# A change to a kernel

A Trainium2 kernel in raw Bass. Each change is traced through the code before it is run; then its result is given, and at the end why.

## The inputs

From the reference program:

~~~python
D_MODEL = 1024
BATCH = 1
SEQ = 2048
DEPTH = 1
DEC_BATCH = 8
DEC_SEQ = 16
PAST_LEN = 4096
CHUNK = 64
POOL_WINDOWS = (2, 4, 8, 16)
POOL_PAST = max(POOL_WINDOWS) - 1
POOL_WIDTH = D_MODEL // 4
POOL_GROUP = POOL_WIDTH // len(POOL_WINDOWS)
CONV_WIDTH = 3 * D_MODEL // 8
CONV_K = 31
SCONV_WIDTH = D_MODEL - POOL_WIDTH - CONV_WIDTH
SCONV_K = 3
MIX_WIDTH = POOL_WIDTH + CONV_WIDTH + SCONV_WIDTH
IN_WIDTH = POOL_WIDTH + 2 * CONV_WIDTH + 3 * SCONV_WIDTH
D_FF = -(-8 * D_MODEL // (3 * 256)) * 256
EPS = 1e-6
kernel_name = 'hybrid_pool_conv_streaming_step'
_drawn_inputs = setup_inputs
def setup_inputs(seed: int = 0) -> dict:
    key = jax.random.key(seed)
    ks = jax.random.split(key, 25)
    f32 = jnp.float32
    def nrm(k, shape, s):
        return jax.random.normal(k, shape, f32) * s
    D = D_MODEL
    return {
        'x_prompt': nrm(ks[0], (BATCH, SEQ, D), 1.0),
        'x_sample': nrm(ks[1], (DEC_BATCH, DEC_SEQ, D), 1.0),
        'c_prompt': nrm(ks[2], (BATCH, D), 1.0),
        'c_sample': nrm(ks[3], (DEC_BATCH, D), 1.0),
        'state_pool': nrm(ks[4], (DEPTH, DEC_BATCH, POOL_PAST, POOL_WIDTH), 1.0),
        'state_conv': nrm(ks[5], (DEPTH, DEC_BATCH, CONV_K - 1, CONV_WIDTH), 0.5),
        'state_sconv': nrm(ks[6], (DEPTH, DEC_BATCH, SCONV_K - 1, SCONV_WIDTH), 1.0),
        'w_ada': nrm(ks[7], (DEPTH, D, 6 * D), 0.5 * D ** -0.5),
        'b_ada': nrm(ks[8], (DEPTH, 6 * D), 0.02),
        'g_pre_mix': 1.0 + nrm(ks[9], (DEPTH, D), 0.05),
        'g_post_mix': 1.0 + nrm(ks[10], (DEPTH, D), 0.05),
        'g_pre_ffn': 1.0 + nrm(ks[11], (DEPTH, D), 0.05),
        'g_post_ffn': 1.0 + nrm(ks[12], (DEPTH, D), 0.05),
        'w_in': nrm(ks[13], (DEPTH, D, IN_WIDTH), D ** -0.5),
        'w_pool': nrm(ks[14], (DEPTH, len(POOL_WINDOWS), POOL_GROUP, POOL_GROUP), POOL_GROUP ** -0.5),
        's_pool': 1.0 + nrm(ks[15], (DEPTH, POOL_WIDTH), 0.05),
        'w_dw': nrm(ks[16], (DEPTH, CONV_K, CONV_WIDTH), CONV_K ** -0.5),
        'b_dw': nrm(ks[17], (DEPTH, CONV_WIDTH), 0.02),
        'ln_g': 1.0 + nrm(ks[18], (DEPTH, CONV_WIDTH), 0.05),
        'ln_b': nrm(ks[19], (DEPTH, CONV_WIDTH), 0.02),
        'w_sc': nrm(ks[20], (DEPTH, SCONV_K, SCONV_WIDTH), SCONV_K ** -0.5),
        'w_out': nrm(ks[21], (DEPTH, MIX_WIDTH, D), MIX_WIDTH ** -0.5),
        'w_gate': nrm(ks[22], (DEPTH, D, D_FF), D ** -0.5),
        'w_up': nrm(ks[23], (DEPTH, D, D_FF), D ** -0.5),
        'w_down': nrm(ks[24], (DEPTH, D_FF, D), D_FF ** -0.5),
    }
def setup_inputs(seed=0):
    import zlib
    import numpy as np
    out = dict(_drawn_inputs(seed))
    spreads = {}
    factors = {'g_post_mix': 3.474,
     'g_pre_ffn': 2.9,
     'g_post_ffn': 4.042,
     's_pool': 7.748,
     'b_dw': 8.0,
     'ln_g': 7.315,
     'ln_b': 37.401}
    for name, (base, spread) in spreads.items():
        noise = np.random.default_rng([zlib.crc32(name.encode()), seed]).standard_normal(out[name].shape)
        drawn = base * np.exp(spread * noise) if base else spread * noise
        out[name] = __import__('jax').numpy.asarray(drawn.astype(out[name].dtype))
    for name, factor in factors.items():
        out[name] = (out[name] * factor).astype(out[name].dtype)
    return out
~~~

## The kernel

This version passes the check below. Parts that the changes do not touch are left out, as marked.

~~~python
from contextlib import ExitStack
import concourse.bass as bass
from concourse import mybir
F32 = mybir.dt.float32
F32R = mybir.dt.float32r
BF16 = mybir.dt.bfloat16
ALU = mybir.AluOpType
ACT = mybir.ActivationFunctionType
P = 128
D = 1024
KD = D // P
T_SAMPLE, T_PROMPT = 128, 2048
SEQS, STEPS = 8, 16
TILES = (T_SAMPLE + T_PROMPT) // P
TB = 3
NT = [2, 3, 3, 3, 3, 3]
NB = len(NT)
T0 = [sum(NT[:b]) for b in range(NB)]
# ... lines 19 to 23 left out
ROWS = 1 + SEQS
C_PAD, STRIPS = 32, 4
BIAS = C_PAD * (STRIPS - 1) + ROWS
MOD_K = BIAS + 1
WINDOWS = (2, 4, 8, 16)
PAST = max(WINDOWS) - 1
NPOOL, NCONV, NSC = 2, 3, 3
TAPS, STAPS = 31, 3
HIST, SHIST = TAPS - 1, STAPS - 1
NMIX = NPOOL + NCONV + NSC
FF = 2816
WSUM = 512
NF = FF // P
ORDER = [("a", 0), ("g", 0), ("a", 1), ("g", 1), ("a", 2), ("g", 2), ("h", 0), ("c", 0), ("b", 0),
         ("h", 1), ("c", 1), ("b", 1), ("h", 2), ("c", 2), ("b", 2), ("x", 0), ("x", 1)]
NIN = len(ORDER)
# ... lines 40 to 46 left out
RING = 6
G_RING = 3
# ... lines 49 to 58 left out
STREAM = [("in", 0, j_) for j_ in range(NIN)]
# ... lines 60 to 74 left out
UNIT = {key: n for n, key in enumerate(STREAM)}
NORMS = [("M", 0), ("M", 1), ("F", 0)]
RES = [("mix", 0)]
for c_ in range(1, NB):
    if c_ + 1 < NB:
        NORMS.append(("M", c_ + 1))
    NORMS.append(("F", c_))
    RES += [("mix", c_), ("ffn", c_ - 1)]
# ... lines 83 to 94 stand in the diff
E_ONES, E_SELP, E_SELS, E_CNT = 0, P, 2 * P, 3 * P
E_FOLD = E_CNT + NPOOL * PAST
E_END = E_FOLD + ROWS
# ... lines 98 to 101 left out
        self.sem, self.n = sem, 0
# ... lines 103 to 106 left out
def norm(kind, b):
    return NORMS.index((kind, b))
def tiles_before_norm(q):
    return sum(NT[b] for _, b in NORMS[:q])
def loads_before_norm(q):
    return sum(NT[b] for kind, b in NORMS[:q] if kind == "M")
def tiles_before_res(r):
    return sum(NT[b] for _, b in RES[:r])
def tile_order(r):
# ... lines 116 to 122 stand in the diff
    return tiles_before_res(r + 1)
def evac_count(b, j):
    return NIN * b + j + 1
# ... lines 126 to 129 left out
def build(nc, x_all, c_all, consts, consts_a, cols, gpost, b_ada, w_ada, w_mix, w_pool, w_gu, w_dn,
# ... lines 131 to 133 left out
    with ctx:
        def sb(name, shape, dt=F32, scope=ctx, align=ALIGN):
            return scope.enter_context(nc.sbuf_tensor(name, shape, dt, align_bytes=align))
        def sem(name):
            return ctx.enter_context(nc.semaphore(name))
# ... lines 139 to 156 left out
        gate1 = sb("gate1", [P, D])
        gate2 = sb("gate2", [P, D])
        gate2_first = sb("gate2_first", [P, D])
        h_f = sb("h_f", [P, 2, N])
        xt = sb("xt", [P, TB, D])
        xr = sb("xr", [P, TB, D])
# ... lines 163 to 166 left out
        rstd_m = sb("rstd_m", [P, TB])
# ... lines 168 to 172 left out
        with ExitStack() as under:
# ... lines 174 to 181 left out
            gate1_first = sb("gate1_first", [P, D], scope=under)
# ... lines 183 to 188 left out
        ps = ctx.enter_context(nc.psum_tensor("ps", [P, 8, 512], F32))
# ... lines 190 to 204 left out
        res_landed = sem("res_landed")
        stored = sem("stored")
# ... lines 207 to 215 left out
        gates_made = sem("gates_made")
        w_hi = sem("w_hi")
        w_lo = sem("w_lo")
        w_used = sem("w_used")
# ... lines 220 to 222 left out
        t_full = sem("t_full")
# ... lines 224 to 227 left out
        evac_done = sem("evac_done")
# ... lines 229 to 241 left out
        y_lo_ready = sem("y_lo_ready")
        mix_ssq = sem("mix_ssq")
        mix_rstd = sem("mix_rstd")
# ... lines 245 to 250 stand in the diff
        g_lo_ready = sem("g_lo_ready")
        act_step = sem("act_step")
        vec_step = sem("vec_step")
# ... lines 254 to 256 left out
        y_v = y_all.rearrange("(n p) d -> p n d", p=P)
# ... lines 258 to 267 left out
        def y_low(i):
            kind, j = Y[i]
            return y_pr[:, SLOT[kind] + j, :]
        def y_high(i):
            if Y[i][0] == "g":
                return y_ws[:, Y[i][1], 0:N]
            kind, j = HIGH[Y[i]]
            return y_pr[:, SLOT[kind] + j, :]
        def sum_bank(r, t):
            return 0 if r == RES.index(("mix", NB - 1)) and t == 0 else 2 + 2 * t
# ... lines 278 to 283 stand in the diff
        def h_float(q, k):
            if NORMS[q][1] == 0:
                return (h_wait if q else h_first)[:, k, :]
# ... lines 287 to 291 left out
        def _(sp):
# ... lines 293 to 301 left out
            def load(*key):
                n = UNIT[key]
                if n >= RING:
                    sp.wait_ge(w_used, n - RING + 1)
# ... lines 306 to 308 left out
            def load_x(b):
                for t in range(NT[b]):
                    sp.dma_start(xt[:, t, :], x_v[:, T0[b] + t, :]).then_inc(x_landed, 16)
            def load_res(src, b):
                for t in range(NT[b]):
                    sp.dma_start(xr[:, t, :], src[:, T0[b] + t, :]).then_inc(res_landed, 16)
            def store(dst, kind, b):
                sp.wait_ge(res_tiles, res_all(RES.index((kind, b))))
                sp.dma_start(dst[:, T0[b]:T0[b] + NT[b], :], xr[:, 0:NT[b], :]).then_inc(stored, 16)
            def wait_stored(kind, b):
                sp.wait_ge(stored, 16 * (RES.index((kind, b)) + 1))
# ... lines 320 to 334 left out
            for j in range(NIN):
# ... lines 336 to 343 left out
                if j == 8:
                    sp.wait_ge(t_full, KD)
# ... lines 346 to 377 left out
            for c in range(NB):
                for k in range(NMIX):
                    load("out", c, k)
                    if c == 0 and k == 1:
                        sp.wait_ge(four_used, len(FOURS))
                        for i, dst in enumerate((gate1, gate2)):
                            sp.dma_start(dst[:, :], gpost[i:i + 1, :].to_broadcast([P, D])).then_inc(gpost_landed, 16)
                        load_res(x_v, 0)
                if c + 1 < NB:
                    for j in range(0 if c else EARLY, NIN):
# ... lines 388 to 392 left out
                        if j == 15 and c:
                            wait_stored("mix", c)
                            sp.wait_ge(xn_ready, norm("F", c) + 1)
                            load_res(x1_v, c - 1)
                if c:
                    for k in range(NF):
# ... lines 399 to 401 left out
                        if c == NB - 1 and k == 14:
                            wait_stored("mix", c)
                            sp.wait_ge(xn_ready, norm("F", c) + 1)
                            load_res(x1_v, c - 1)
                for m in range(NF):
                    for i in range(2):
                        load("gu", c, m, i)
                    if m == 4 and c + 2 < NB:
                        sp.wait_ge(t_full, KD * (norm("F", c) + 1))
                        if c:
                            sp.wait_ge(res_tiles, res_all(RES.index(("ffn", c - 1))))
# ... lines 413 to 415 left out
                    if m == 9:
                        if c:
                            wait_stored("ffn", c - 1)
                        else:
                            wait_stored("mix", 0)
                            sp.wait_ge(xn_ready, norm("F", 0) + 1)
                        load_res(*((x_v, c + 1) if c + 1 < NB else (x1_v, c)))
                    if m == 15 and c == NB - 2:
                        store_states(True)
# ... lines 425 to 435 stand in the diff
                return nc.tensor.matmul(out, lhsT, rhs, start=start, stop=stop, skip_group_check=True)
            def wait_split(n):
                pe.wait_ge(w_lo, splits(n))
            def ada_group(g):
                pe.wait_ge(pre_landed[g], 16 * STRIPS)
                for k in range(KD):
                    strip = C_PAD * (k % STRIPS)
                    out = ps[strip:strip + C_PAD, 2 + g, :].rearrange("p (a n) -> p a n", a=STRIPS)
                    last = nc.tensor.matmul(out, c_s[:, k, :], pre[:, STRIPS * g:STRIPS * g + STRIPS, k * P:(k + 1) * P],
                                            start=k < STRIPS, stop=k >= STRIPS, tile_position=(0, strip),
                                            skip_group_check=True)
                last.then_inc(pre_used, 1)
            def ada_units(f):
# ... lines 449 to 453 left out
                for h in range(2):
                    for i in range(STRIPS):
                        strip = C_PAD * i
                        last = nc.tensor.matmul(ps[strip:strip + C_PAD, 2 + 2 * ADA_PAIR[g] + h, :], c_s[:, k0 + i, :],
                                                four_place(f, i)[:, 512 * h:512 * h + 512], start=k0 == 0,
                                                stop=k0 + STRIPS == KD, tile_position=(0, strip), skip_group_check=True)
                last.then_inc(four_used, 1)
            def ada_columns(bank, ks):
                for i in range(2):
                    for n, k in enumerate(ks):
                        o = (i * len(ks) + n) * ROWS
                        last = mm(ps[:, bank, o:o + ROWS], mod[:, i, k * P:(k + 1) * P],
                                  con_a[0:MOD_K, E_FOLD:E_FOLD + ROWS], True, True)
                last.then_inc(cols_full, 1)
# ... lines 468 to 472 left out
            def gate_rows(i):
                e, row = E_SELP if i % 2 else E_SELS, PART_ROW[5 if i >= 2 else 2]
                pe.wait_ge(ada_read, PART_READ[5 if i >= 2 else 2])
                if i:
                    pe.wait_ge(gates_made, i)
                else:
                    pe.wait_ge(mod_ready, 2 * GROUPS + 2)
                for h in range(2):
                    last = mm(ps[:, 6 + h, :], con_a[0:MOD_K, e:e + P], mod[:, row, 512 * h:512 * h + 512], True, True)
                last.then_inc(gates_full, 1)
            def transposes(q, k):
                if k == 0:
                    pe.wait_ge(xn_ready, q + 1)
                if q == norm("F", 0) and k < 2:
                    pe.wait_ge(mix_read, res_all(0))
                if k >= 2:
                    pe.wait_ge(t_read, KD * q + k - 1)
# ... lines 490 to 496 stand in the diff
                    if wait_h:
                        pe.wait_ge(h_lo_ready, KD * q + k + 1)
# ... lines 499 to 504 stand in the diff
                pe.wait_ge(evac_done, evac_count(0, j - 2))
                pe.wait_ge(w_landed[n % RING], landed(n))
                for k in range(KD):
                    last = mm(ps[:, j % 2, 0:NT[0] * P], chan(raw[:, n % RING, :])[:, k, :], h_first[:, k, :],
                              k == 0, k == KD - 1)
# ... lines 510 to 516 stand in the diff
                elif b == 1:
                    pe.wait_ge(t_read, KD * (q + 1))
# ... lines 519 to 525 stand in the diff
                        s, c, bank = n % RING, slice(t * P, (t + 1) * P), sum_bank(r, t)
                        if first and before is not None:
                            before(t)
                        if t == tiles[0]:
                            pe.wait_ge(parts, count)
                            wait_split(n)
                        for st, mv, one, two in ((high, whi, first, False), (high, wlo, False, False),
                                                 (low, whi, False, end)):
                            for h in range(2):
                                w = slice(512 * h, 512 * h + 512)
# ... lines 536 to 542 stand in the diff
                def before(t):
                    if r and t < NT[RES[r - 1][1]]:
                        pe.wait_ge(mix_read, res_tile(r - 1, t))
                    if c == 0:
                        pe.wait_ge(*((stage_read, stage(0, 1 + 2 * t)) if t < 2 else (gates_made, 2)))
                    if c and t == TB - 1:
                        pe.wait_ge(silu_ready, ff_count(c - 1, NF - 1))
                        pe.wait_ge(g_ready, ff_count(c - 1, NF - 1))
# ... lines 551 to 557 stand in the diff
                for k in ks:
                    at = NF * b + k
                    units.append((UNIT["dn", b, k], g_hi[:, at % G_RING, :], g_lo[:, at % G_RING, :], k == 0, k == NF - 1,
                                  g_lo_ready, at + 1))
                def before(t):
                    if t < NT[RES[r - 1][1]] and sum_bank(r - 1, t) == sum_bank(r, t):
                        pe.wait_ge(mix_read, res_tile(r - 1, t))
                    if t == TB - 1:
                        pe.wait_ge(silu_ready, ff_count(b, NF - 1))
                        pe.wait_ge(g_ready, ff_count(b, NF - 1))
                by_rows(r, tile_order(r) if b == NB - 1 else range(NT[b]), units, before)
            def gate_up(b, m):
                q, w = norm("F", b), NT[b] * P
                for i in range(2):
                    n = UNIT["gu", b, m, i]
# ... lines 573 to 579 stand in the diff
                        pe.wait_ge(mix_read, res_tile(RES.index(("ffn", b - 1)), NT[b - 1] - 1) if b else res_all(0))
                    wait_split(n)
                    by_columns(n, ps[:, gu_bank(m, i), 0:w], q, w, m == 0 and i == 0)
            def statistics(b, i):
                w = NT[b] * P
                out = ps[:, 2 + i, 0:w]
                if i < NPOOL:
# ... lines 587 to 590 left out
                    last = mm(out, w_pl[:, i, :], pslot("g", i)[:, 0:w], True, True)
                elif b and i == 2:
                    pe.wait_ge(z_summed, b)
                    last = mm(out, ones, pslot("g", 2)[:, 0:w], True, True)
                elif b:
                    pe.wait_ge(zsq_summed, b)
                    last = mm(out, ones, pslot("b", 0)[:, 0:w], True, True)
                elif i == 2:
                    pe.wait_ge(z_ready, NCONV * (b + 1))
                    for j in range(NCONV):
                        last = mm(out, ones, pslot("a", j)[:, 0:w], j == 0, j == NCONV - 1)
                else:
                    pe.wait_ge(zsq_ready, NCONV * (b + 1))
                    for j in range(NCONV):
                        last = mm(out, ones, pslot("b", j)[:, 0:w], j == 0, j == NCONV - 1)
                last.then_inc(stage_full, 1)
# ... lines 607 to 624 left out
            pe.wait_ge(evac_done, evac_count(0, NIN - 1))
# ... lines 626 to 644 left out
            for c in range(NB):
# ... lines 646 to 653 left out
                if c + 1 < NB:
                    for j in range(0 if c else EARLY, NIN):
# ... lines 656 to 659 left out
                        elif c == 0 and j == EARLY + 5:
                            gate_rows(3)
                        if c == 0:
                            for ch in F_AFTER.get(j, ()):
# ... lines 664 to 673 stand in the diff
                                pe.wait_ge(evac_done, evac_count(c + 1, NIN - 1))
                            transposes(norm("F", c), ch)
                for m in range(NF):
                    if c + 1 < NB and m == STATS_AT[c]:
# ... lines 678 to 684 stand in the diff
                down(NB - 1, [k])
            down(NB - 1, range(NF - G_RING, NF))
        @block.scalar
        def _(act):
# ... lines 689 to 692 left out
                nc.scalar.activation(whi[:, s, :], raw[:, s, :], ACT.Copy).then_inc(w_hi, 1)
            def ahead(*key):
# ... lines 695 to 701 stand in the diff
                        act.wait_ge(x_landed, 16 * (loads_before_norm(q) + NT[b]))
                    src = xt[:, t, :]
# ... lines 704 to 710 stand in the diff
                    .then_inc(x_ssq, 1)
            def x_normalise(q, t):
                kind, b = NORMS[q]
                if t == 0:
                    act.wait_ge(x_rstd, q + 1)
                    if kind == "F":
                        act.wait_ge(t_full, KD * q)
                src = xt if kind == "M" else xr
                i = nc.scalar.activation(xt[:, t, :], src[:, t, :], ACT.Copy, scale=rstd_x[:, t:t + 1])
                if t == NT[b] - 1:
# ... lines 721 to 729 stand in the diff
                        act.wait_ge(mix_ssq, tiles_before_res(r) + i)
                    nc.scalar.activation(junk[:, :], bank_pair(sum_bank(r, t)), ACT.Square, scale=D ** -0.5,
                                         accum_out=ssq_m[:, t:t + 1]).then_inc(mix_ssq, 1)
            def modulate(q, k):
                kind, b = NORMS[q]
                ph, w, c0 = int(kind == "F"), NT[b] * P, P if b == 0 else 0
# ... lines 736 to 739 left out
                act.wait_ge(t_full, KD * q + k + 1)
                if KD * q + k >= 2 and q != norm("F", 0):
# ... lines 742 to 744 left out
                nc.scalar.activation(h_float(q, k)[:, c0:w], ps[:, t_bank(q, k), c0:w], ACT.Identity,
                                     scale=shsc[:, 2 * ph + 1, k, 0:1], bias=shsc[:, 2 * ph, k, 0:1])\
                    .then_inc(t_read, 1)
# ... lines 748 to 753 stand in the diff
                w = NT[b] * P
                act.wait_ge(w_used, UNIT["in", b, j] + 1)
                src = ps[:, in_bank(b, j), 0:w]
# ... lines 757 to 759 left out
                elif b == 0:
# ... lines 761 to 766 left out
                i.then_inc(evac_done, 1)
# ... lines 768 to 777 left out
            def centred_squares(b):
                w = NT[b] * P
                for j in range(NCONV):
                    act.wait_ge(zc_ready, NCONV * b + j + 1)
                    nc.scalar.activation(pslot("b", j)[:, 0:w], pslot("a", j)[:, 0:w], ACT.Square).then_inc(zsq_ready, 1)
# ... lines 783 to 792 left out
            def y_split(b, i):
# ... lines 794 to 802 left out
                nc.scalar.activation(y_high(i)[:, 0:w], pslot(kind, c)[:, 0:w], ACT.Copy).then_inc(y_hi_ready, 1)
# ... lines 804 to 812 left out
            def hidden_high(b, k):
                at = NF * b + k
                act.wait_ge(g_ready, at + 1)
                if at >= G_RING:
                    b0, k0 = divmod(at - G_RING, NF)
                    act.wait_ge(w_used, UNIT["dn", b0, k0] + 1)
                w = NT[b] * P
                nc.scalar.activation(g_hi[:, at % G_RING, 0:w], g_f[:, k, 0:w], ACT.Copy).then_inc(g_hi_ready, 1)
# ... lines 821 to 827 left out
            def ada_out(g):
                act.wait_ge(four_used, FOURS.index(2 * g + 1) + 1)
# ... lines 830 to 865 left out
            for j in range(3):
                ahead("in", 1, j)
# ... lines 868 to 871 left out
            for c in range(NPOOL):
                pooled_out(0, c)
# ... lines 874 to 882 stand in the diff
            conformer_out(0)
            ahead("in", 1, 5)
            evacuate(1, 5)
            for c in range(NB):
                for k in range(NMIX):
                    ahead("out", c, k)
                    if 0 < c < NB - 1:
                        for ch in CHUNKS_AFTER.get(k, []):
                            modulate(norm("M", c + 1), ch)
                            h_split(norm("M", c + 1), ch)
                    elif c and k >= NMIX - G_RING:
                        hidden_high(c - 1, k - (NMIX - G_RING))
                if c + 1 < NB:
                    j0 = 0 if c else EARLY
                    for j in range(j0, NIN):
# ... lines 898 to 903 stand in the diff
                                modulate(norm("F", 0), ch)
                        if j == j0 + 3:
                            for t in range(NT[c]):
                                x_square(norm("F", c), t)
                        if j == j0 + 5:
                            for t in range(NT[c]):
# ... lines 910 to 929 stand in the diff
                        if k >= 6 and k % 2 == 0 and ch < KD:
                            modulate(norm("F", c), ch)
                            h_split(norm("F", c), ch)
                for m in range(NF):
                    if c and m == 0:
                        mix_squares("ffn", c - 1)
                    for i in range(2):
                        ahead("gu", c, m, i)
                    act.wait_ge(w_used, UNIT["gu", c, m, 0] + 1)
# ... lines 939 to 946 left out
                    if c + 2 < NB and m == 11:
                        for t in range(NT[c + 2]):
                            x_normalise(norm("M", c + 2), t)
                    if c + 1 < NB:
                        s = STATS_AT[c]
                        if m == s:
                            for i in range(NPOOL):
                                pooled_out(c + 1, i)
                            mean_out(c + 1)
                            for i in range(NY1):
# ... lines 957 to 965 stand in the diff
            for k in range(NF):
                if k + 4 < NF:
                    ahead("dn", NB - 1, k)
                if k + 2 < NF:
                    hidden_high(NB - 1, k + 2)
            mix_squares("ffn", NB - 1)
        @block.gpsimd
        def _(pool):
# ... lines 974 to 983 left out
            def x_rstds(kind, b):
                q = norm(kind, b)
                pool.wait_ge(x_ssq, tiles_before_norm(q + 1))
                rstd(ssq_x, rstd_x, 0, NT[b], x_rstd)
# ... lines 988 to 993 stand in the diff
                    for i, t in enumerate(order[1:]):
                        pool.wait_ge(mix_ssq, tiles_before_res(r) + i + 2)
                        rstd(ssq_m, rstd_m, t, t + 1, mix_rstd)
                else:
                    pool.wait_ge(mix_ssq, res_all(r))
                    lo, hi = min(order[1:]), max(order[1:])
                    if hi - lo == len(order) - 2:
# ... lines 1001 to 1018 left out
        def _(dve):
# ... lines 1020 to 1023 left out
            tt = nc.vector.tensor_tensor
            stt = nc.vector.scalar_tensor_tensor
            def seqs(ap):
                return ap.rearrange("p (s t) -> p s t", s=SEQS)
            def low(n):
                s = n % RING
                dve.wait_ge(w_hi, splits(n))
                tt(wlo[:, s, :], raw[:, s, :], whi[:, s, :].bitcast(F32), ALU.subtract).then_inc(w_lo, 1)
            def ahead(*key):
                n = UNIT[key] + LEAD
                if n < TOTAL and not whole(n):
                    low(n)
            def columns(i, bank, ks):
# ... lines 1037 to 1041 left out
                stt(shsc[:, 2 * i + 1, at, :], src[:, 1, :, :], 1.0,
                    col[:, g0:g0 + n].unsqueeze(2).to_broadcast([P, n, ROWS]), ALU.add, ALU.mult).then_inc(mod_ready, 1)
            def gate(i, bank):
                dve.wait_ge(gates_full, i + 1)
                src = ps[:, bank:bank + 2, :].rearrange("p a n -> p (a n)")
                dst, by = ((gate1_first, gate1), (gate1, gate1), (gate2_first, gate2), (gate2, gate2))[i]
                tt(dst[:, :], src, by[:, :], ALU.mult).then_inc(gates_made, 1)
            def modulate_samples(q, k):
# ... lines 1050 to 1052 left out
                dve.wait_ge(t_full, KD * q + k + 1)
# ... lines 1054 to 1060 left out
            def h_rest(q, k):
                w = NT[NORMS[q][1]] * P
                dve.wait_ge(h_hi_ready, KD * q + k + 1)
                tt(h_lo[:, k, 0:w], h_float(q, k)[:, 0:w], h_hi[:, k, 0:w].bitcast(F32), ALU.subtract)\
                    .then_inc(h_lo_ready, 1)
            def hidden_low(b, k):
                at, w = NF * b + k, NT[b] * P
# ... lines 1068 to 1095 stand in the diff
                w = NT[b] * P
                np_ = w - c0
                pc = slice(c0, w)
                def raw_in(kind, j):
                    if b == 1 and (kind, j) in ORDER[:EARLY]:
                        return early[:, ORDER.index((kind, j)), :]
# ... lines 1102 to 1112 left out
                def glu(j):
                    dve.wait_ge(evac_done, evac_count(b, ORDER.index(("g", j))))
# ... lines 1115 to 1125 left out
                def tap(j, k, at):
# ... lines 1127 to 1129 left out
                    elif k == TAPS - 1:
                        z = tokens("a", j)
                        if b == 1:
                            dve.wait_ge(w_used, UNIT["out", 0, NMIX - 1] + 1)
# ... lines 1134 to 1144 left out
                def short_conv(j):
                    dve.wait_ge(evac_done, evac_count(b, ORDER.index(("b", j))))
# ... lines 1147 to 1163 left out
                    tt(h, c, g, ALU.mult).then_inc(yc_ready, 1)
# ... lines 1165 to 1184 left out
                def pooling(c):
                    dve.wait_ge(evac_done, evac_count(b, ORDER.index(("x", c))))
# ... lines 1187 to 1266 left out
            def add_three(b, kind, into, done):
# ... lines 1268 to 1270 left out
                tt(into, into, x2, ALU.add).then_inc(done, 1)
            def sum_z(b):
                dve.wait_ge(z_ready, NCONV * (b + 1))
                dve.wait_ge(evac_done, evac_count(b, NIN - 1))
# ... lines 1275 to 1278 left out
            def centre(b):
                w = NT[b] * P
                dve.wait_ge(stage_read, stage(b, 2))
                for j in range(NCONV):
                    z = pslot("a", j)[:, 0:w]
                    tt(z, z, pslot("g", 2)[:, 0:w], ALU.subtract).then_inc(zc_ready, 1)
            def y_rest(b, i0, i1):
                w = NT[b] * P
                for i in range(i0, i1):
                    dve.wait_ge(y_hi_ready, NMIX * b + i + 1)
                    tt(y_low(i)[:, 0:w], pslot(*Y[i])[:, 0:w], y_high(i)[:, 0:w].bitcast(F32), ALU.subtract)\
                        .then_inc(y_lo_ready, 1)
            def normalise(b):
# ... lines 1292 to 1298 left out
                for j in range(NCONV):
                    z = pslot("a", j)[:, 0:w]
                    tt(z, z, r, ALU.mult).then_inc(zn_ready, 1)
# ... lines 1302 to 1318 left out
            for j in range(NIN):
                if j >= RING - LEAD:
                    ahead("in", 0, j)
                    advance(mixer, IN_FIRST)
            for k in range(KD):
                h_rest(1, k)
# ... lines 1325 to 1334 stand in the diff
            mixer = mixing(1)
            advance(mixer, 5)
            normalise(0)
            ahead("in", 1, 4)
# ... lines 1339 to 1344 left out
            for c in range(NB):
# ... lines 1346 to 1356 left out
                if c + 1 < NB:
                    j0 = 0 if c else EARLY
                    for j in range(j0, NIN):
# ... lines 1360 to 1367 left out
                        first, count = IN_PROJ[c + 1]
                        if j >= first and j != j0 + 1:
                            advance(mixer, count)
                        if c and j >= NIN - 2:
                            hidden_low(c - 1, j - (NIN - 2))
                if c == 0:
                    for ch in range(KD):
# ... lines 1375 to 1385 stand in the diff
                        if c + 1 < NB:
                            advance(mixer, IN_DOWN)
                for m in range(NF):
                    if c and m == 0:
                        residual("ffn", c - 1)
                    for i in range(2):
                        ahead("gu", c, m, i)
                    if c + 1 < NB:
# ... lines 1394 to 1396 left out
                        elif m == s - 1:
                            finish(mixer)
                            sum_z(c + 1)
                        elif m == s + 1:
                            centre(c + 1)
# ... lines 1402 to 1410 stand in the diff
                        dve.wait_ge(states_stored, 48)
                    dve.wait_ge(silu_ready, ff_count(c, m))
                    dve.wait_ge(w_used, UNIT["gu", c, m, 1] + 1)
                    tt(g_f[:, m, 0:w], ps[:, gu_bank(m, 1), 0:w], s_buf[:, m % 2, 0:w], ALU.mult).then_inc(g_ready, 1)
                    if c + 1 == NB and m >= NF - 2:
                        hidden_low(c, m - (NF - 2))
            for k in range(NF):
                if k + 4 < NF:
# ... lines 1419 to 1425 stand in the diff
           w_gate, w_up, w_down):
    import numpy as np
# ... lines 1428 to 1431 left out
    def channel_cols(a):
        n, ch = a.shape
# ... lines 1434 to 1469 left out
    def state_cols(a):
        bb, rows, ch = a.shape
# ... lines 1472 to 1494 left out
~~~

## The check

Each version is built for the chip and then run in the instruction-level simulator with its race detector on. The run must end, and the outputs must be finite and agree with the reference within bounds. A version can fail by a data race, a semaphore race, a deadlock, NaN or inf, wrong values, a read of memory that it has not written, or a refusal by the build. The simulator fills memory that was never written with NaN and refuses most reads of bytes that still belong to an earlier tile.

## Change 1, to the kernel above

~~~diff
--- before.py
+++ after.py
@@ -83,12 +83,13 @@
 RES.append(("ffn", NB - 1))
 CHUNKS_AFTER = {0: [0, 1], 1: [2], 2: [3], 3: [4], 4: [5], 5: [6], 6: [7]}
 STATS_AT = [14, 8, 8, 8, 8]
+VAR_BEHIND = [4, 3, 3, 3, 3]
 IN_FIRST, IN_BETWEEN, IN_EARLY, IN_OUT = 7, 1, 10, 2
 IN_PROJ = [None, (6, 4), (5, 3), (5, 3), (5, 3), (5, 3)]
 IN_DOWN = 3
 IN_GATE_UP = [5, 5, 5, 5, 5]
 HEAD = 8
-F_AFTER = {13: (0, 1), 14: (2, 3), 15: (4, 5), 16: (6, 7)}
+F_AFTER = {12: (0, 1), 13: (2, 3), 14: (4, 5), 15: (6, 7)}
 ADA_PAIR = (0, 1, 0, 0, 1, 1)
 C_ID, C_EPS, C_NHALF = 0, P, P + TB
 C_END = C_NHALF + TB
@@ -116,7 +117,10 @@
     kind, b = RES[r]
     if NT[b] == 2:
         return [0, 1]
-    return [2, 0, 1] if kind == "ffn" else [1, 2, 0] if b == NB - 1 else [0, 1, 2]
+    return [2, 0, 1] if kind == "ffn" else [1, 0, 2] if b == NB - 1 else [0, 1, 2]
+BY_TILE = [RES.index(("mix", NB - 1)), len(RES) - 1]
+def tile_ends(r, i):
+    return (NT[NB - 1] - 1) * BY_TILE.index(r) + i + 1
 def res_tile(r, t):
     return tiles_before_res(r) + tile_order(r).index(t) + 1
 def res_all(r):
@@ -245,6 +249,8 @@
         mix_read = sem("mix_read")
         tile_done = sem("tile_done")
         res_tiles = sem("res_tiles")
+        last_half = sem("last_half")
+        h_free = sem("h_free")
         silu_ready = sem("silu_ready")
         g_ready = sem("g_ready")
         g_hi_ready = sem("g_hi_ready")
@@ -278,6 +284,8 @@
         def bank_pair(bank):
             return ps[:, bank:bank + 2, :].rearrange("p a n -> p (a n)")
         def in_bank(b, j):
+            if b == 1 and j == NIN - 1:
+                return 4
             return j % 2 + (2 if b == 0 and j < 2 else 0)
         def t_bank(q, k):
             return k % 2 + (2 if q == norm("F", 0) else 0)
@@ -425,11 +433,16 @@
             for k in range(NF):
                 load("dn", NB - 1, k)
             r = RES.index(("ffn", NB - 1))
-            for t in tile_order(r):
+            for t in tile_order(r)[:-1]:
                 sp.wait_ge(res_tiles, res_tile(r, t))
                 sp.dma_start(y_v[:, T0[NB - 1] + t, :], xr[:, t, :]).then_inc(stored, 16)
+            t = tile_order(r)[-1]
+            sp.wait_ge(last_half, 1)
+            sp.dma_start(y_v[:, T0[NB - 1] + t, 0:512], xr[:, t, 0:512]).then_inc(stored, 16)
+            sp.wait_ge(res_tiles, res_tile(r, t))
+            sp.dma_start(y_v[:, T0[NB - 1] + t, 512:D], xr[:, t, 512:D]).then_inc(stored, 16)
             sp.wait_ge(states_stored, 16 * 6)
-            sp.wait_ge(stored, 16 * (len(RES) - 1 + NT[NB - 1]))
+            sp.wait_ge(stored, 16 * (len(RES) + NT[NB - 1]))
         @block.tensor
         def _(pe):
             def mm(out, lhsT, rhs, start, stop):
@@ -490,7 +503,7 @@
                 for t in range(NT[NORMS[q][1]]):
                     last = nc.tensor.transpose(ps[:, t_bank(q, k), t * P:(t + 1) * P], xt[:, t, k * P:(k + 1) * P], ident)
                 last.then_inc(t_full, 1)
-            def by_columns(n, out, q, w, wait_h):
+            def by_columns(n, out, q, w, wait_h, free=False):
                 s = n % RING
                 w_h, w_l = chan(whi[:, s, :]), chan(wlo[:, s, :])
                 for k in range(KD):
@@ -499,6 +512,8 @@
                     mm(out, w_h[:, k, :], h_hi[:, k, 0:w], k == 0, False)
                     mm(out, w_h[:, k, :], h_lo[:, k, 0:w], False, False)
                     last = mm(out, w_l[:, k, :], h_hi[:, k, 0:w], False, k == KD - 1)
+                    if free and k < KD - 1:
+                        last.then_inc(h_free, 1)
                 last.then_inc(w_used, 1)
             def project_whole(j):
                 n = UNIT["in", 0, j]
@@ -510,7 +525,9 @@
                 last.then_inc(w_used, 1)
             def project(b, j):
                 n, q, w = UNIT["in", b, j], norm("M", b), NT[b] * P
-                if j >= 2:
+                if in_bank(b, j) == 4:
+                    pe.wait_ge(mix_read, res_all(0))
+                elif j >= 2:
                     pe.wait_ge(evac_done, evac_count(b, j - 2))
                 elif b == 0:
                     pe.wait_ge(ada_read, j + 1)
@@ -519,7 +536,7 @@
                 else:
                     pe.wait_ge(t_read, KD * q + KD - 1 + j)
                 wait_split(n)
-                by_columns(n, ps[:, in_bank(b, j), 0:w], q, w, j == 0)
+                by_columns(n, ps[:, in_bank(b, j), 0:w], q, w, j == 0, b == 1 and j == NIN - 1)
             def by_rows(r, tiles, units, before=None):
                 for t in tiles:
                     for n, high, low, first, end, parts, count in units:
@@ -536,7 +553,7 @@
                                 last = mm(ps[:, bank + h, :], st[:, c], mv[:, s, w], one, two)
                         if t == tiles[-1]:
                             last.then_inc(w_used, 1)
-                        elif end and r == len(RES) - 1:
+                        elif end and r in BY_TILE:
                             last.then_inc(tile_done, 1)
             def mix_out(c, k):
                 n, r = UNIT["out", c, k], RES.index(("mix", c))
@@ -551,7 +568,7 @@
                     elif c == NB - 1 and t == 0:
                         pe.wait_ge(silu_ready, ff_count(c - 1, NF - 2))
                         pe.wait_ge(g_ready, ff_count(c - 1, NF - 2))
-                by_rows(r, range(NT[c]), [(n, y_high(k), y_low(k), k == 0, k == NMIX - 1, y_lo_ready, NMIX * c + k + 1)],
+                by_rows(r, tile_order(r), [(n, y_high(k), y_low(k), k == 0, k == NMIX - 1, y_lo_ready, NMIX * c + k + 1)],
                         before)
             def down(b, ks):
                 r, units = RES.index(("ffn", b)), []
@@ -573,7 +590,7 @@
                     if m >= 2:
                         pe.wait_ge(g_ready if i else silu_ready, ff_count(b, m - 2))
                     elif m == 0 and b == 0:
-                        pe.wait_ge(evac_done, evac_count(1, NIN - 1))
+                        pe.wait_ge(evac_done, evac_count(1, NIN - 2))
                     elif m == 0:
                         pe.wait_ge(t_read, KD * q + KD - 1 + i)
                     elif i == 0:
@@ -664,10 +681,7 @@
                                 transposes(norm("F", 0), ch)
                 if c:
                     for k in range(NF):
-                        if c < NB - 1 or k >= G_RING:
-                            down(c - 1, [k])
-                        elif k == 0:
-                            down(c - 1, range(G_RING))
+                        down(c - 1, [k])
                         ch = (k - 6) // 2
                         if k >= 6 and k % 2 == 0 and ch < KD:
                             if ch == 0 and c + 1 < NB:
@@ -678,7 +692,7 @@
                         pe.wait_ge(mix_read, res_all(RES.index(("ffn", c - 1)) if c else 0))
                         for i in range(3):
                             statistics(c + 1, i)
-                    if c + 1 < NB and m == STATS_AT[c] + 3:
+                    if c + 1 < NB and m == STATS_AT[c] + VAR_BEHIND[c]:
                         statistics(c + 1, 3)
                     gate_up(c, m)
             for k in range(NF - G_RING):
@@ -695,7 +709,7 @@
                 n = UNIT[key] + LEAD
                 if n < TOTAL and not whole(n):
                     high(n)
-            def x_square(q, t):
+            def x_square(q, t, i=None):
                 kind, b = NORMS[q]
                 if kind == "M":
                     if t == 0:
@@ -704,7 +718,7 @@
                 else:
                     act.wait_ge(res_tiles, res_tile(RES.index(("mix", b)), t))
                     src = xr[:, t, :]
-                before = tiles_before_norm(q) + t
+                before = tiles_before_norm(q) + (t if i is None else i)
                 if before:
                     act.wait_ge(x_ssq, before)
                 nc.scalar.activation(junk[:, :], src, ACT.Square, scale=D ** -0.5, accum_out=ssq_x[:, t:t + 1])\
@@ -721,9 +735,11 @@
                     i.then_inc(xn_ready, 1)
             def mix_squares(kind, b):
                 r = RES.index((kind, b))
+                if r:
+                    act.wait_ge(mix_rstd, 2 * r)
                 for i, t in enumerate(tile_order(r)):
-                    if r == len(RES) - 1 and i < NT[b] - 1:
-                        act.wait_ge(tile_done, i + 1)
+                    if r in BY_TILE and i < NT[b] - 1:
+                        act.wait_ge(tile_done, tile_ends(r, i))
                     else:
                         act.wait_ge(w_used, UNIT[("out", b, NMIX - 1) if kind == "mix" else ("dn", b, NF - 1)] + 1)
                     if tiles_before_res(r) + i:
@@ -748,6 +764,8 @@
             def h_split(q, k):
                 w = NT[NORMS[q][1]] * P
                 act.wait_ge(t_read, KD * q + k + 1)
+                if q == norm("F", 0):
+                    act.wait_ge(*((h_free, k + 1) if k < KD - 1 else (w_used, UNIT["in", 1, NIN - 1] + 1)))
                 nc.scalar.activation(h_hi[:, k, 0:w], h_float(q, k)[:, 0:w], ACT.Copy).then_inc(h_hi_ready, 1)
             def evacuate(b, j):
                 kind, c = ORDER[j]
@@ -874,9 +892,9 @@
             mean_out(0)
             for i in range(NY1):
                 y_split(0, i)
+            centred_squares(0)
             ahead("in", 1, 3)
             evacuate(1, 3)
-            centred_squares(0)
             var_out(0)
             ahead("in", 1, 4)
             evacuate(1, 4)
@@ -898,6 +916,9 @@
                         ahead("in", c + 1, j)
                         if j == j0:
                             mix_squares("mix", c)
+                        if c == 0 and j == NIN - 1:
+                            for ch in range(KD):
+                                h_split(norm("F", 0), ch)
                         evacuate(c + 1, j)
                         if c == 0:
                             for ch in F_AFTER.get(j, ()):
@@ -910,20 +931,17 @@
                                 x_normalise(norm("F", c), t)
                         if c and j >= NIN - 2:
                             hidden_high(c - 1, j - (NIN - 2))
-                if c == 0:
-                    for ch in range(KD):
-                        h_split(norm("F", 0), ch)
-                else:
+                if c:
                     if c + 1 == NB:
                         mix_squares("mix", c)
                     for k in range(NF):
                         ahead("dn", c - 1, k)
                         if k + 2 < NF and (k or c < NB - 1):
                             hidden_high(c - 1, k + 2)
-                        if c + 1 == NB and k == 0:
-                            for t in range(NT[c]):
-                                x_square(norm("F", c), t)
                         if c + 1 == NB and k == 2:
+                            for i, t in enumerate(tile_order(RES.index(("mix", c)))):
+                                x_square(norm("F", c), t, i)
+                        if c + 1 == NB and k == 4:
                             for t in range(NT[c]):
                                 x_normalise(norm("F", c), t)
                         ch = (k - 6) // 2
@@ -957,9 +975,9 @@
                                 y_split(c + 1, i)
                         elif m == s + 2:
                             centred_squares(c + 1)
-                        elif m == s + 3:
+                        elif m == s + VAR_BEHIND[c]:
                             var_out(c + 1)
-                        elif m == s + 5:
+                        elif m == s + VAR_BEHIND[c] + 2:
                             conformer_out(c + 1)
                     elif m >= NF - 2:
                         hidden_high(c, m - (NF - 2))
@@ -988,6 +1006,8 @@
             def mix_rstds(kind, b):
                 r = RES.index((kind, b))
                 order = tile_order(r)
+                if r:
+                    pool.wait_ge(res_tiles, tiles_before_res(r))
                 pool.wait_ge(mix_ssq, tiles_before_res(r) + 1)
                 rstd(ssq_m, rstd_m, order[0], order[0] + 1, mix_rstd)
                 if r == len(RES) - 1:
@@ -1068,28 +1088,39 @@
                 s = at % G_RING
                 dve.wait_ge(g_hi_ready, at + 1)
                 tt(g_lo[:, s, 0:w], g_f[:, k, 0:w], g_hi[:, s, 0:w].bitcast(F32), ALU.subtract).then_inc(g_lo_ready, 1)
+            def weigh(kind, b, i):
+                r = RES.index((kind, b))
+                t = tile_order(r)[i]
+                if i == 0:
+                    c = b if kind == "mix" else b + 1
+                    dve.wait_ge(t_full, KD * (norm("F", c) + (kind == "ffn")) if c < NB else KD * len(NORMS))
+                dve.wait_ge(mix_ssq, tiles_before_res(r) + i + 1)
+                by = (gate1_first if kind == "mix" else gate2_first) if b == 0 and t == 0 else \
+                    (gate1 if kind == "mix" else gate2)
+                if r == 0 and i == 0:
+                    dve.wait_ge(gates_made, 2)
+                tt(xt[:, t, :], bank_pair(sum_bank(r, t)), by[:, :], ALU.mult).then_inc(mix_read, 1)
+            def join(kind, b, i):
+                r = RES.index((kind, b))
+                t = tile_order(r)[i]
+                if i == 0:
+                    dve.wait_ge(res_landed, 16 * res_all(r))
+                if i < 2 or r == len(RES) - 1:
+                    dve.wait_ge(mix_rstd, 2 * r + 1 + i)
+                dve.wait_ge(mix_read, res_tile(r, t))
+                if r == len(RES) - 1 and i == NT[b] - 1:
+                    stt(xr[:, t, 0:512], xt[:, t, 0:512], rstd_m[:, t:t + 1], xr[:, t, 0:512], ALU.mult, ALU.add)\
+                        .then_inc(last_half, 1)
+                    stt(xr[:, t, 512:D], xt[:, t, 512:D], rstd_m[:, t:t + 1], xr[:, t, 512:D], ALU.mult, ALU.add)\
+                        .then_inc(res_tiles, 1)
+                else:
+                    stt(xr[:, t, :], xt[:, t, :], rstd_m[:, t:t + 1], xr[:, t, :], ALU.mult, ALU.add)\
+                        .then_inc(res_tiles, 1)
             def residual(kind, b):
-                r = RES.index((kind, b))
-                order = tile_order(r)
-                c = b if kind == "mix" else b + 1
-                dve.wait_ge(t_full, KD * (norm("F", c) + (kind == "ffn")) if c < NB else KD * len(NORMS))
-                def scaled(i, t):
-                    if i < 2 or r == len(RES) - 1:
-                        dve.wait_ge(mix_rstd, 2 * r + 1 + i)
-                    by = (gate1_first if kind == "mix" else gate2_first) if b == 0 and t == 0 else \
-                        (gate1 if kind == "mix" else gate2)
-                    stt(xt[:, t, :], bank_pair(sum_bank(r, t)), rstd_m[:, t:t + 1], by[:, :], ALU.mult, ALU.mult)\
-                        .then_inc(mix_read, 1)
-                scaled(0, order[0])
-                for i, t in enumerate(order):
-                    if i + 1 < len(order) and r < len(RES) - 1:
-                        scaled(i + 1, order[i + 1])
-                    if i == 0:
-                        dve.wait_ge(res_landed, 16 * res_all(r))
-                    dve.wait_ge(mix_read, res_tile(r, t))
-                    tt(xr[:, t, :], xt[:, t, :], xr[:, t, :], ALU.add).then_inc(res_tiles, 1)
-                    if i + 1 < len(order) and r == len(RES) - 1:
-                        scaled(i + 1, order[i + 1])
+                for i in range(NT[b]):
+                    weigh(kind, b, i)
+                for i in range(NT[b]):
+                    join(kind, b, i)
             def mixing(b):
                 first = b == 0
                 c0 = P if first else 0
@@ -1325,10 +1356,11 @@
                 advance(mixer, IN_BETWEEN)
                 if k == 3:
                     columns(1, 7, range(KD))
-            for j in range(3):
+            for j in range(2):
                 ahead("in", 1, j)
                 advance(mixer, IN_EARLY)
             finish(mixer)
+            ahead("in", 1, 2)
             centre(0)
             y_rest(0, 0, NY1)
             ahead("in", 1, 3)
@@ -1375,11 +1407,14 @@
                         h_rest(norm("F", 0), ch)
                 else:
                     if c + 1 == NB:
-                        residual("mix", c)
+                        for i in range(NT[c]):
+                            weigh("mix", c, i)
                     for k in range(NF):
                         ahead("dn", c - 1, k)
                         if k + 2 < NF and (k or c < NB - 1):
                             hidden_low(c - 1, k + 2)
+                        if c + 1 == NB and k < NT[c]:
+                            join("mix", c, k)
                         ch = (k - 6) // 2
                         if k >= 6 and k % 2 == 0 and ch < KD:
                             h_rest(norm("F", c), ch)
@@ -1402,9 +1437,9 @@
                             y_rest(c + 1, 0, NY1)
                         elif m == s + 2:
                             sum_squares(c + 1)
-                        elif m == s + 4:
+                        elif m == s + VAR_BEHIND[c] + 1:
                             normalise(c + 1)
-                        elif m == s + 6:
+                        elif m == s + VAR_BEHIND[c] + 3:
                             y_rest(c + 1, NY1, NMIX)
                     w = NT[c] * P
                     if c == 0 and m == 0:
@@ -1419,7 +1454,9 @@
                     ahead("dn", NB - 1, k)
                 if k + 2 < NF:
                     hidden_low(NB - 1, k + 2)
-            residual("ffn", NB - 1)
+            for i in range(NT[NB - 1]):
+                weigh("ffn", NB - 1, i)
+                join("ffn", NB - 1, i)
 def kernel(x_prompt, x_sample, c_prompt, c_sample, state_pool, state_conv, state_sconv,
            w_ada, b_ada, g_pre_mix, g_post_mix, g_pre_ffn, g_post_ffn,
            w_in, w_pool, s_pool, w_dw, b_dw, ln_g, ln_b, w_sc, w_out,
~~~

### Trace

1. Hunks in order.
- Constants: `VAR_BEHIND`; `F_AFTER` one j earlier; mix-5 `tile_order` becomes [1,0,2]; `BY_TILE`, `tile_ends`.
- Semaphores `last_half` and `h_free` are added.
- `in_bank(1,16)` becomes 4.
- SP's final stores: the last tile goes out in halves, and the `stored` total changes.
- `by_columns` increments `h_free`; `project` and gate_up's m=0 get different waits.
- `tile_done` also covers mix 5; `mix_out` walks `tile_order`; `down(4,[k])` is no longer batched.
- Statistics 3 moves by `VAR_BEHIND`.
- Scalar: `x_square` index, `mix_squares` waits, `h_split` waits and position, `centred_squares(0)` earlier, mix-5 `x_square`/`x_normalise` later.
- Pool: `mix_rstds` waits for `res_tiles`.
- Vector: `residual` is split into `weigh` and `join`; early `ahead`; mix 5 and ffn 5 interleaving.

2. Bank 4 for input unit (1,16). RES[0] is mix 0, two tiles, in banks 2-3 and 4-5. The projection now does `pe.wait_ge(mix_read, res_all(0))`, that is 2. Each `weigh` waits for `mix_ssq` before its read, so the Scalar read of bank 4 is finished too. After the evacuation the next visible writer of bank 4 is `statistics(1,2)`, which waits for `z_summed`; `sum_z` itself waits for `evac_count(b, NIN - 1)`. Both ends of the bank's use are ordered.

3. Does gate_up at m=0, b=0 still find its banks free with `evac_count(1, NIN - 2)`? Units 14 and 15 sit in banks 0 and 1, and count 15 covers both; unit 16 is no longer there. `gu_bank` is left out, but the m=1 wait on the last tile's `mix_read` fits banks 6-7 for odd m and 0-1 for even m. The reduced wait is enough under that layout.

4. `h_split` of F0 now precedes `evacuate(1,16)`, while unit 16 still reads `h_hi` of M1. For k=0, `h_free` reaches 1 on the third matmul of chunk 0, after both reads of `h_hi[:,0]` and the read of `h_lo[:,0]`. k=6 needs 7; k=7 has no `h_free` increment, and it waits `w_used` for `UNIT["in",1,16]+1`. Matmuls complete in program order on the TensorEngine, as the Trainium skill says. `h_rest` follows `h_hi_ready`, so `h_lo` is covered through the same chain.

5. Can those splits deadlock? Unit 16 on the TensorEngine needs `mix_read`≥2 (Vector, j=7) and `w_lo` for a unit whose high part was made LEAD units earlier. `ahead("in",1,16)` is issued before the splits. The splits' `t_read` needs are 17..24, and chunks 6 and 7 are modulated at j=15 by the new `F_AFTER`. The sequence drains. The sample half's synchronisation is in left-out lines; in the old program those modulations were followed equally closely by the splits.

6. `F_AFTER` at j=12: is `xt` normalised? `evacuate(1,5)` stands just before the loop, which gives EARLY=6, so `x_square` is at j=9 and `x_normalise` at j=11. The TensorEngine transposes after unit 12, with `xn_ready`≥3. j=12 is still after 11 on Scalar, so no cycle.

7. `weigh`/`join`. `weigh` writes `xt[:,t]` = bank × gate after `t_full`, with the old thresholds; one PSUM input and one SBUF input is legal. `join` reads `xt`, `rstd_m` and `xr`, waiting `mix_read` for its tile. Removed with the old form: `mix_read` no longer implies `mix_rstd`. Does anything overwrite `ssq_m` or `rstd_m` early? `mix_squares` now waits `mix_rstd` ≥ 2r (two increments per earlier r), and the pool waits `res_tiles` ≥ `tiles_before_res(r)`, so earlier joins have read `rstd_m`. Both reuse hazards are closed.

8. `join` waits by index: i=0 needs 2r+1, i=1 needs 2r+2, i=2 is covered by 2r+2. For mix 5, order[1:] is [0,2], lo=0, hi=2, so the pool takes the left-out else branch. The old [2,0] had the same lo and hi and took it too; the unseen lines are not judged. `gates_made`≥2 in `weigh` for r=0: gates 0 and 1 come from this same Vector queue and were needed by the old residual at the same place, so they were issued earlier.

9. Tile order for mix 5: banks t1=4-5, t0=0-1, t2=6-7. Two `tile_done` increments for t=1 and 0, then `w_used`. Scalar waits `tile_ends` 1 and 2; ffn 5 uses 3 and 4, and its two `tile_done` increments come from `down(NB-1, range(NF-G_RING, NF))`. The `before` waits go by t, so reordering keeps each with its bank.

10. `down(4,[0])`: t=0 uses banks 2-3, whose earlier ffn 3 read was awaited in `mix_out(5)`; t=1 waits count +1, t=2 waits +3. Is there a cycle with the Vector queue? All three `weigh` calls precede its k loop and need only `mix_squares`, which precedes Scalar's k loop. At k=1 `hidden_high(4,3)` needs unit dn 0, which needs those reads. At k=2 Scalar runs `hidden_high(4,4)`, then `x_square`, which waits for Vector's join 2. Vector's k=2 `hidden_low(4,4)` needs that earlier high only. k=4 runs `x_normalise`; `transposes` comes after `down` 6, whose `g_lo` is from k=4. No cycle appears.

11. SP: at k=14 it waits `xn_ready`, which Scalar reaches at k=4; `ahead` there needs units only LEAD past dn 4, loaded well before. The store of mix 5 is in left-out lines; its exact place cannot be checked.

12. `x_square` with i: thresholds go up by i while `ssq_x[:,t]` is by t, and the pool reads after all three. `x_normalise` overwrites `xt` only after `x_rstd`, hence after every join. That order holds.

13. `VAR_BEHIND[0]`=4: statistics 3 and `var_out` at m=18, `normalise` 19, `conformer_out` 20, `y_rest` 21, and NF is 22, so the last still runs. For c≥1 the value 3 reproduces the old 3, 4, 5 and 6.

14. Early part: `centred_squares(0)` before `evacuate(1,3)` waits `zc_ready` from `centre(0)`, which needs `mean_out(0)`, earlier on Scalar. Vector runs `finish(mixer)`, `ahead("in",1,2)`, `centre(0)`; Scalar's matching `ahead` is already past. It drains, and `pslot("b",j)` has been consumed by the finished mixer.

15. Final stores: 11 whole ones, two tiles and two halves make 15; `len(RES) + NT[5]` is 12+3=15. The first half waits `last_half`, the second waits the last `res_tiles`. Interleaved `weigh`/`join` waits `mix_rstd` 2r+1+i, and the pool gives one increment per tile there.

16. Forecast: no fault follows from the printed lines. The riskiest new access is `h_split` overwriting `h_hi` under unit 16, closed by `act.wait_ge(*((h_free, k + 1) ...` with `w_used` for the last chunk. The remaining risk is in unseen lines: the mix-5 store position and the pool's else branch. A pass is expected.

Verdict before the run: it passes the check (chance of passing: 77 in 100).

### Result

The version passed the check. It also gave the right result on a Trainium2 chip.

## Why change 1 passed

A near version failed with a data race:

~~~text
PsumBankConflict: PSUM bank conflict (core 0): DVE READ(ps) and the earlier Activation READ(ps) both use PSUM bank 2, partitions 0-31, and nothing orders them: the earlier instruction is Activation instruction #384 and engine DVE is only synchronized with Activation instructions through #383.
Prior Instruction I-15778 : ACT Activation wait:S[mix_ssq]>=5 out=[dt.bfloat16@junk_set:[[1024, 128], [1, 1024]], dt.float32@ssq_m_set:[[3, 128], [1, 1]]] in=[dt.float32@ps_set+1024:[[4096, 128], [1, 1024]], 0, 0.03125, 0] func=ActivationFunctionType.Square  update:S[mix_ssq]++1
[cut]
~~~

From that version to this one (the hunks that bear on the fault; 7 others are left out):

~~~diff
--- before.py
+++ after.py
@@ -1098,8 +1095,5 @@
                     c = b if kind == "mix" else b + 1
                     dve.wait_ge(t_full, KD * (norm("F", c) + (kind == "ffn")) if c < NB else KD * len(NORMS))
-                if r in BY_TILE and i < NT[b] - 1:
-                    dve.wait_ge(tile_done, tile_ends(r, i))
-                else:
-                    dve.wait_ge(w_used, UNIT[("out", b, NMIX - 1) if kind == "mix" else ("dn", b, NF - 1)] + 1)
+                dve.wait_ge(mix_ssq, tiles_before_res(r) + i + 1)
                 by = (gate1_first if kind == "mix" else gate2_first) if b == 0 and t == 0 else \
                     (gate1 if kind == "mix" else gate2)
~~~

The two passes over the sum banks are where this could most easily break. `mix_squares` has the ScalarEngine read `bank_pair(sum_bank(r, t))`, and the new `weigh` has the VectorEngine read the same banks without needing `rstd_m`. The old `residual` was held behind `mix_rstd`, which Pool raises after `mix_ssq`; the split removes that wait from the PSUM read. `dve.wait_ge(mix_ssq, tiles_before_res(r) + i + 1)` replaces it.

The near version waited there only for the sums, on `tile_done` or `w_used`. Its message names an Activation read waiting `mix_ssq>=5` at offset 1024, bank 2. With 2 + 3 earlier tiles, that is ffn 0, tile 0. The DVE instruction is not printed; likely it is `weigh("ffn", 0, 0)`. The passing line makes it wait for 6, after that square.

The rule that two reads of one bank and quadrant need an order comes from the message, and the Trainium skill's PSUM page agrees: ScalarE-read with VectorE-read raised the collision error on every execute. The line also makes `mix_read` stand for both reads, so TensorEngine waits such as `pe.wait_ge(mix_read, res_all(0))` are enough.

The trace in hindsight. Step 2 decided it: "Each `weigh` waits for `mix_ssq` before its read". It was applied there to bank 4, and the conflict between the two readers was never raised. Step 16 ranked `h_split` under unit 16 as riskiest instead.

Step 3 is false in "count 15 covers both": `evac_count(1, NIN - 2)` is 17 + 15 + 1 = 33.

The other counts hold: `tile_ends` 1 to 4, `h_free` 7, `t_read` 17 to 24, 15 stores.

The result settles, for the simulated run, the doubts over the mix 5 store and Pool's else branch. Steps 3 (`gu_bank`), 5, 6 (`EARLY` inferred as 6), 8 and 11 leaned on left-out lines.

To carry over. When a PSUM read on one engine is moved ahead of a wait that also ordered it after another engine's read of the same bank, check that a new wait on that other read's completion replaces it; waiting for the matmul alone is not enough.
